# A change to a kernel

A Trainium2 kernel in raw Bass. Each change is traced through the code before it is run; then its result is given, and at the end why.

## The inputs

From the reference program:

~~~python
D_MODEL = 1024
BATCH = 1
SEQ = 256
DEPTH = 2
D_PLE = 256
HEAD_DIM = 64
FOX_WIDTH = D_MODEL // 2
FOX_HEADS = FOX_WIDTH // HEAD_DIM
HGRN_WIDTH = D_MODEL // 2
HGRN_HEADS = HGRN_WIDTH // HEAD_DIM
HGRN_KEY_DIM = HEAD_DIM
HGRN_VAL_DIM = HEAD_DIM
D_MIX = FOX_WIDTH + HGRN_WIDTH
IN_SPLIT_SIZES = (FOX_WIDTH, FOX_WIDTH, FOX_WIDTH, FOX_HEADS, HGRN_WIDTH, HGRN_WIDTH, HGRN_WIDTH, HGRN_WIDTH)
D_IN = sum(IN_SPLIT_SIZES)
IN_SPLIT_IDX = tuple(int(v) for v in np.cumsum(IN_SPLIT_SIZES)[:-1])
Q_BLOCK = 128
CHUNK = 64
D_FF = 2816
N_EXPERTS = 8
TOP_K = 2
D_EXPERT = 3584
N_DENSE = (DEPTH + 1) // 2
N_MOE = DEPTH // 2
EPS = 1e-6
kernel_name = "hybrid_fox_hgrn2_moe_ple_trunk"
_drawn_inputs = setup_inputs
def setup_inputs(seed: int = 0) -> dict:
    key = jax.random.key(seed)
    ks = jax.random.split(key, 21)
    def nrm(k, shape, scale):
        return jax.random.normal(k, shape, jnp.float32) * scale
    def gain(k, shape):
        return 1.0 + nrm(k, shape, 0.02)
    return {
        'x': nrm(ks[0], (BATCH, SEQ, D_MODEL), 1.0),
        'p': nrm(ks[1], (DEPTH, BATCH, SEQ, D_PLE), 1.0),
        'w_in': nrm(ks[2], (DEPTH, D_MODEL, D_IN), D_MODEL ** -0.5),
        'fox_gate_bias': 2.0 + nrm(ks[3], (DEPTH, FOX_HEADS), 0.5),
        'fox_out_gain': gain(ks[4], (DEPTH, FOX_WIDTH)),
        'hgrn_lb_logits': nrm(ks[5], (DEPTH, HGRN_WIDTH), 0.1),
        'hgrn_out_gain': gain(ks[6], (DEPTH, HGRN_WIDTH)),
        'w_out': nrm(ks[7], (DEPTH, D_MIX, D_MODEL), D_MIX ** -0.5),
        'mix_norm_gain': gain(ks[8], (DEPTH, D_MODEL)),
        'ffn_norm_gain': gain(ks[9], (DEPTH, D_MODEL)),
        'ple_norm_gain': gain(ks[10], (DEPTH, D_MODEL)),
        'w_ffn_gate': nrm(ks[11], (N_DENSE, D_MODEL, D_FF), D_MODEL ** -0.5),
        'w_ffn_up': nrm(ks[12], (N_DENSE, D_MODEL, D_FF), D_MODEL ** -0.5),
        'w_ffn_down': nrm(ks[13], (N_DENSE, D_FF, D_MODEL), D_FF ** -0.5),
        'w_router': nrm(ks[14], (N_MOE, D_MODEL, N_EXPERTS), D_MODEL ** -0.5),
        'w_exp_gate': nrm(ks[15], (N_MOE, N_EXPERTS, D_MODEL, D_EXPERT), D_MODEL ** -0.5),
        'w_exp_up': nrm(ks[16], (N_MOE, N_EXPERTS, D_MODEL, D_EXPERT), D_MODEL ** -0.5),
        'w_exp_down': nrm(ks[17], (N_MOE, N_EXPERTS, D_EXPERT, D_MODEL), D_EXPERT ** -0.5),
        'w_ple': nrm(ks[18], (DEPTH, D_PLE, D_MODEL), D_PLE ** -0.5),
        'w_ple_gate': nrm(ks[19], (DEPTH, D_MODEL, D_MODEL), D_MODEL ** -0.5),
        'final_norm_gain': gain(ks[20], (D_MODEL,)),
    }
def setup_inputs(seed=0):
    import zlib
    import numpy as np
    out = dict(_drawn_inputs(seed))
    spreads = {}
    factors = {'hgrn_out_gain': 4.846,
     'ple_norm_gain': 40.115,
     'final_norm_gain': 25.621,
     'ffn_norm_gain': 2.877,
     'fox_out_gain': 2.723}
    for name, (base, spread) in spreads.items():
        noise = np.random.default_rng([zlib.crc32(name.encode()), seed]).standard_normal(out[name].shape)
        drawn = base * np.exp(spread * noise) if base else spread * noise
        out[name] = __import__('jax').numpy.asarray(drawn.astype(out[name].dtype))
    for name, factor in factors.items():
        out[name] = (out[name] * factor).astype(out[name].dtype)
    return out
~~~

## The kernel

This version passes the check below. Parts that the changes do not touch are left out, as marked.

~~~python
from contextlib import ExitStack
import concourse.bass as bass
from concourse import mybir
P = 128
DEPTH = 2
SEQ = 256
TT = SEQ // P
D = 1024
KT = D // P
DPLE = 256
PKT = DPLE // P
HD = 64
NH = 8
W = NH * HD
NP = NH // 2
DIN = 7 * W + NH
DFF = 2816
NE = 8
DEX = 3584
NC = 512
HALF = KT // 2
CHUNK = HALF * NC
RAW = 7
# ... lines 24 to 28 left out
FIELDS = 7
ITEMS = NE + OVER
# ... lines 31 to 46 left out
ROW_NORM = lambda k: (k % 3) * DEPTH * KT + (k // 3) * KT
# ... lines 48 to 82 left out
TURN_NORM = [0, 2, 3, 4, 6, 7]
TURN_MIX = [1, 5]
MOE_NORM = 4
# ... lines 86 to 93 left out
def trunk(nc, x, p, w_in, fox_gate_bias, fox_out_gain, hgrn_lb_logits, hgrn_out_gain, w_out,
# ... lines 95 to 97 left out
    with ctx:
        def sb(name, shape, dt=F32):
            return ctx.enter_context(nc.sbuf_tensor(name, shape, dt))
        def sem(name):
            return ctx.enter_context(nc.semaphore(name))
        def sems(name, n):
            return [sem(f"{name}{i}") for i in range(n)]
        raw_at = (nc.sbuf_base + 31) // 32 * 32
        raw = sb("raw", [P, RAW, CHUNK])
# ... lines 107 to 109 left out
        un = sb("un", [P, TT, D])
        uTh = sb("uTh", [P, KT, SEQ], F32R)
        uTl = sb("uTl", [P, KT, SEQ], F32R)
        hTr_at = (nc.sbuf_base + 31) // 32 * 32
        hTr = sb("hTr", [P, 2, TT * NC], F32R)
# ... lines 115 to 118 left out
        vec = sb("vec", [P, P])
        rows = sb("rows", [P, P])
        ident = sb("ident", [P, P])
        masks = sb("masks", [P, NL, P])
        causal = sb("causal", [P, P])
        before = sb("before", [P, P])
# ... lines 125 to 129 left out
        bias = sb("bias", [P, DEPTH])
        wr = sb("wr", [P, KT, NE])
        iota = sb("iota", [P, P])
# ... lines 133 to 136 left out
        negc = sb("negc", [P, SEQ])
        fgt_at = (nc.sbuf_base + 31) // 32 * 32
        fgt = sb("fgt", [P, 2, SEQ])
        negr = nc.alloc_sbuf_tensor_at("negr", [P, 2, SEQ], F32R, offset=fgt_at)
        eps = sb("eps", [P, 1])
        small_fg = [fgt[:, i, :] for i in range(2)]
# ... lines 143 to 171 left out
        uT = region(10240, KT, SEQ)
# ... lines 173 to 175 left out
        def rounded(name, at, *shape):
            return nc.alloc_sbuf_tensor_at(name, [P, *shape], F32R, offset=work_at + 4 * at)
# ... lines 178 to 184 left out
        sel = region(2048, TT, P)
        xg = region(4096, D)
# ... lines 187 to 192 stand in the diff
        exhT = [[hTr[:, i, r * NC:(r + 1) * NC].rearrange("p (c n) -> p c n", c=4) for i in range(2)] for r in range(2)]
        fgain = region(9216, D)
        fout = region(1024, TT, D)
        psum = [ctx.enter_context(nc.psum_tensor(f"bank{i}", [P, NC], F32)) for i in range(8)]
        def bank(b, *shape):
            if len(shape) == 2:
                return psum[b][:, 0:shape[0] * shape[1]].rearrange("p (a b) -> p a b", a=shape[0])
            return psum[b][:, :]
        at = [0]
        tok = nc.dram_tensor("tok", [SEQ, D], F32).ap()
# ... lines 203 to 207 left out
        ssq, ms, ry, rt = stat(TT), stat(TT), stat(TT), stat(TT)
# ... lines 209 to 214 left out
        logit, top, topf = stat(2 * NE), stat(2 * NE), stat(2 * NE)
# ... lines 216 to 218 left out
        gdiff, gexp, g1, g2 = stat(TT), stat(TT), stat(TT), stat(TT)
        table = stat(FIELDS * NE).rearrange("p (a b) -> p a b", a=FIELDS)
        tprod = small[:, heads_at:heads_at + FIELDS * NE].rearrange("p (a b) -> p a b", a=FIELDS)
        items = stat(FIELDS * (ITEMS + 1)).rearrange("p (a b) -> p a b", a=FIELDS)
        over, nover, hot = stat(NE), stat(NE), stat(NE)
        iitem = stat(6)
# ... lines 225 to 231 left out
        lo_ready = sem("lo_ready")
        gainrow_in = sem("gainrow_in")
        tok_in, xg_in, scattered = sem("tok_in"), sem("xg_in"), sem("scattered")
        pool_turn = sem("pool_turn")
        yb_in = sems("yb_in", TT)
# ... lines 237 to 239 left out
        x_in = sems("x_in", TT)
# ... lines 241 to 243 left out
        wfg_in = sems("wfg_in", DEPTH)
        p_in = sems("p_in", DEPTH)
# ... lines 246 to 250 left out
        rows_known = sem("rows_known")
# ... lines 252 to 254 left out
        dchain = sem("dchain")
# ... lines 256 to 259 left out
        un_ready = sem("un_ready")
        uT_psum = sem("uT_psum")
        tmp_ready = sem("tmp_ready")
        uh_ready = sem("uh_ready")
        uT_ready = sem("uT_ready")
        first_out = sems("first_out", DEPTH)
        first_down = sem("first_down")
# ... lines 267 to 281 stand in the diff
        probs_ready = sems("probs_ready", DEPTH)
        pT_psum = sems("pT_psum", DEPTH)
        pT_ready = sems("pT_ready", DEPTH)
        hgrn_o = sems("hgrn_o", DEPTH)
        fox_o = sems("fox_o", DEPTH)
        hsq, hms, hln, hry = (sems(n, DEPTH) for n in ("hsq", "hms", "hln", "hry"))
        mix_ready = sems("mix_ready", DEPTH)
        ffsil, ffh_ready, ffT_ps, ffT_hi, ffT_ready = (sem(n) for n in ("ffsil", "ffh_ready", "ffT_ps", "ffT_hi", "ffT_ready"))
# ... lines 290 to 295 stand in the diff
        y_ready, hacc, mchain = (sem(n) for n in ("y_ready", "hacc", "mchain"))
        out_ready = sem("out_ready")
        part_sq, part_ms, last_gate = sem("part_sq"), sem("part_ms"), sem("last_gate")
        def rows_of(w2, k0, nk, c0, n):
            return w2[k0 * P:(k0 + nk) * P, c0:c0 + n].rearrange("(k p) n -> p k n", p=P)
# ... lines 301 to 452 left out
        def _(act):
# ... lines 454 to 466 left out
            def norm(k, t):
                nc.scalar.activation(un[:, t, :], h[:, t, :], ACT.Square, accum_out=ssq[:, t:t + 1]).then_inc(sq_done, 1)
                act.wait_ge(sq_done, k * TT + t + 1)
                nc.scalar.activation(ry[:, t:t + 1], ssq[:, t:t + 1], ACT.Sqrt, bias=eps[:, :], scale=1.0 / D).then_inc(ry_ready, 1)
# ... lines 471 to 479 left out
            def hi(n, i):
                s = NSTATIC + n
                act.wait_ge(*exp_filled(n, i))
                act.wait_ge(consumed, i * EXP_LOADS + (s - SPLIT + 1))
                nc.scalar.activation(whi[:, s % SPLIT, :], raw[:, s % RAW, :], ACT.Copy).then_inc(hi_a, 1)
# ... lines 485 to 489 left out
            def unit_exp(l, u):
# ... lines 491 to 495 left out
                for i, hd in enumerate(heads):
                    c = t * NH + hd
                    nc.scalar.activation(probs[u % 2][:, i * n:(i + 1) * n], bank(SBANK[u])[:, i * n:(i + 1) * n], ACT.Exp,
                                         bias=nmax[:, c:c + 1], accum_out=rsum[:, c:c + 1]).then_inc(probs_ready[l], 1)
            def pT_out(l, u):
                act.wait_ge(pT_psum[l], u + 1)
                nc.scalar.activation(probsT[u], bank(SBANK[u], 4, P), ACT.Copy).then_inc(pT_ready[l], 1)
# ... lines 503 to 505 left out
            def head_root(l, j):
                c = slice(j * NH, (j + 1) * NH)
                act.wait_ge(hms[l], j + 1)
                nc.scalar.activation(hy[:, c], hm[:, c], ACT.Ln).then_inc(hln[l], 1)
                act.wait_ge(hln[l], j + 1)
                nc.scalar.activation(hy[:, c], hy[:, c], ACT.Exp, scale=-0.5).then_inc(hry[l], 1)
            def head_hi(l, j):
                half, t = 1 - j // 2, j % 2
                act.wait_ge(tmp_ready, 4 * TURN_MIX[l] + j + 1)
                s = (slice(None), slice(4 * half, 4 * half + 4), slice(t * P, (t + 1) * P))
                nc.scalar.activation(uTh[s], uT[s], ACT.Copy).then_inc(uh_ready, 1)
            def mixer(l):
# ... lines 518 to 533 left out
                nc.scalar.preload_act_table_set("natural_log_exp_and_others")
                if l == 0:
# ... lines 536 to 550 stand in the diff
                        out_of(to[:, 2 * c:2 * c + 2, :], bank(u % 4, 2, SEQ), ACT.Copy, scale, consumed, first + u)
                        hi_upto(first + u + (4 if j == 0 and c == 0 else 5))
                for par in range(2):
                    act.wait_ge(lev[l], 2 * (STEPS - 1) + par + 1)
                    nc.scalar.activation(cross[:, par::2, :], bank(step_bank(STEPS - 1) + par, NP, P), ACT.Copy).then_inc(cross_ready[l], 1)
# ... lines 556 to 580 left out
                if l == 1:
                    act.dma_start(gainrow, ffn_norm_gain[1].rearrange("(a d) -> a d", a=1).to_broadcast([P, D])).then_inc(gainrow_in, 16)
# ... lines 583 to 595 left out
            def p_hi(l):
                act.wait_ge(pT_ps[l], 1)
                nc.scalar.activation(pT[0][:, :, :], bank(P_BANK[l], PKT, SEQ), ACT.Copy).then_inc(pT_hi[l], 1)
# ... lines 599 to 659 left out
            act.wait_ge(h_ready[2], 4)
# ... lines 661 to 668 left out
            act.wait_ge(h_ready[3], 2)
# ... lines 670 to 676 left out
            act.wait_ge(h_ready[3], 4)
# ... lines 678 to 680 left out
            def tokens_hi(i, q):
                act.wait_ge(xT_ps, i * 2 + (q + 1))
                nc.scalar.activation(uTeh[:, 4 * q:4 * q + 4, :], bank(TOKENS[q], 4, P), ACT.Copy).then_inc(euh_ready, 1)
            def last_hi(t):
                for q in range(2):
                    act.wait_ge(uT_psum, 4 * TURN_NORM[5] + 2 * t + q + 1)
                    s = slice(t * P, (t + 1) * P)
                    nc.scalar.activation(uTh[:, 4 * q:4 * q + 4, s], bank(4 + 2 * t + q, 4, P), ACT.Copy).then_inc(uh_ready, 1)
            def y_out(i):
                act.wait_ge(consumed, i * EXP_LOADS + (NSTATIC + EXP_LOADS))
# ... lines 691 to 717 stand in the diff
            def item(i, ahead):
                for n, (kind, r, hf) in enumerate(EXP_ORDER):
# ... lines 720 to 772 left out
        def _(dve):
            V = nc.vector
            chain = [0]
            def link(ins):
                chain[0] += 1
                ins.then_inc(dchain, 1)
                dve.wait_ge(dchain, chain[0])
# ... lines 780 to 785 left out
            def lo_part(n):
                return V.tensor_tensor(wlo[:, n % RAW, :], raw[:, n % RAW, :], whi[:, n % SPLIT, :].bitcast(F32),
                                       ALU.subtract).then_inc(lo_ready, 1)
# ... lines 789 to 793 left out
            def lo(n, i):
                dve.wait_ge(hi_a, i * EXP_LOADS + (NSTATIC + n + 1))
                lo_part(NSTATIC + n)
            def norm_root(k, t):
                c = slice(t, t + 1)
                dve.wait_ge(sq_done, k * TT + t + 1)
                V.tensor_scalar(ms[:, c], ssq[:, c], 1.0 / D, EPS, ALU.mult, ALU.add).then_inc(dchain, 1)
# ... lines 801 to 805 left out
            def norm(k, t):
                norm_root(k, t)
                normed(t)
            def normed(t):
                V.tensor_scalar(un[:, t, :], h[:, t, :], ry[:, t:t + 1], rt[:, t:t + 1], ALU.mult, ALU.mult).then_inc(un_ready, 1)
            def norm_gained(k, t, rows_in):
                norm_root(k, t)
# ... lines 813 to 822 stand in the diff
            def gained(turn, t, row):
                for q in range(2):
                    dve.wait_ge(uT_psum, 4 * turn + 2 * t + q + 1)
                    g = vec[:, row[q]:row[q] + 4].unsqueeze(2).to_broadcast([P, 4, P])
                    V.tensor_tensor(uT[:, 4 * q:4 * q + 4, t * P:(t + 1) * P], bank(4 + 2 * t + q, 4, P), g,
                                    ALU.mult).then_inc(tmp_ready, 1)
            def gains_rest(turn, t):
                for q in range(2):
                    s = (slice(None), slice(4 * q, 4 * q + 4), slice(t * P, (t + 1) * P))
                    dve.wait_ge(uh_ready, split_before(turn) + 2 * t + q + 1)
                    V.tensor_tensor(uTl[s], uT[s], uTh[s].bitcast(F32), ALU.subtract).then_inc(uT_ready, 1)
            def norm_rows(k):
                return [ROW_NORM(k), ROW_NORM(k) + 4]
            top2 = top.rearrange("p (t e) -> p t e", t=TT)
# ... lines 837 to 842 left out
            def rows_to_put(i):
# ... lines 844 to 848 left out
                V.scalar_tensor_tensor(put_row, row_sb, -2.0, unused, ALU.add, ALU.add).then_inc(put_ready, 1)
# ... lines 850 to 852 left out
            def choose_slots():
                for t in range(TT):
                    V.tensor_scalar(sel[:, t, :], iota[:, :], iitem[:, t:t + 1], None, ALU.is_equal).then_inc(sel_ready, 1)
# ... lines 856 to 862 stand in the diff
                V.tensor_scalar(oh1[:, c], iota[:, 0:NE], topf[:, t * NE:t * NE + 1], None, ALU.is_equal).then_inc(dchain, 1)
                chain[0] += 1
                link(V.tensor_scalar(oh2[:, c], iota[:, 0:NE], topf[:, t * NE + 1:t * NE + 2], None, ALU.is_equal))
            def add_to_h(t, n, of, ready):
                hv_ = h[:, t, n * NC:(n + 1) * NC]
                V.tensor_tensor(hv_, of, hv_, ALU.add).then_inc(ready, 1)
# ... lines 869 to 878 left out
            def mixer(l):
# ... lines 880 to 882 left out
                if l == 1:
                    for m in range(NP):
                        V.tensor_scalar(fT[:, m, :], fT[:, m, :], oml[:, l, m:m + 1], lb[:, l, m:m + 1], ALU.mult, ALU.add).then_inc(dchain, 1)
                        chain[0] += 1
                    for m in range(NP):
# ... lines 888 to 894 stand in the diff
                link(V.tensor_scalar(small_fg[0], bank(2)[:, 0:SEQ], bias[:, l:l + 1], None, ALU.add))
                link(V.tensor_scalar(small_fg[1], small_fg[0], -1.0, None, ALU.mult))
                V.tensor_tensor(small_fg[1], small_fg[1], small_fg[0], ALU.min).then_inc(fg_abs[l], 1)
# ... lines 898 to 901 left out
                lo_upto(first + 6)
# ... lines 903 to 909 stand in the diff
                def unit_max(u):
# ... lines 911 to 914 left out
                    cm = causal[:, :].unsqueeze(1).to_broadcast([P, len(heads), P])
# ... lines 916 to 927 left out
                def take(s):
# ... lines 929 to 931 left out
                    for par in range(2):
# ... lines 933 to 936 left out
                        else:
# ... lines 938 to 942 left out
                            of = bank(b + par)[:, 0:TT * NP * HD].rearrange("p (a b m) -> p a b m", a=TT * NP, m=m)
                            V.copy_predicated(to, mask, of).then_inc(lev_d[l], 1)
                def mean_square(j):
# ... lines 946 to 948 left out
                    if j >= 2:
# ... lines 950 to 952 left out
                        V.tensor_tensor(hm[:, c], hm[:, c], ht[:, c], ALU.add).then_inc(hms[l], 1)
                    else:
                        V.tensor_scalar(hm[:, c], hm[:, c], EPS, None, ALU.add).then_inc(hms[l], 1)
# ... lines 956 to 972 left out
                def head_gained(j):
                    half, t = 1 - j // 2, j % 2
                    row = (ROW_FOX if half == 0 else ROW_HGRN) + l * NP
                    dve.wait_ge(uT_psum, 4 * TURN_MIX[l] + j + 1)
                    g = vec[:, row:row + 4].unsqueeze(2).to_broadcast([P, 4, P])
                    V.tensor_tensor(uT[head_part(j)], bank((FOX_BANK if half == 0 else HGRN_BANK)[t], 4, P), g, ALU.mult).then_inc(tmp_ready, 1)
                def head_rest(j):
                    s = head_part(j)
# ... lines 981 to 988 stand in the diff
                if l == 0:
# ... lines 990 to 1044 left out
            def p_lo(l):
                dve.wait_ge(pT_hi[l], 1)
                V.tensor_tensor(pT[1][:, :, :], bank(P_BANK[l], PKT, SEQ), pT[0][:, :, :].bitcast(F32), ALU.subtract).then_inc(pT_rd[l], 1)
# ... lines 1048 to 1111 left out
            for t in range(TT):
                dve.wait_ge(ffT_hi, 2 * (FFR - 1) + t + 1)
                V.tensor_tensor(lastT[1][:, t, :, :], bank(2 + t, 4, P)[:, 0:2, :], lastT[0][:, t, :, :].bitcast(F32),
                                ALU.subtract).then_inc(ffT_ready, 1)
# ... lines 1116 to 1133 left out
            norm(3, 0)
            gains(TURN_NORM[3], 0, norm_rows(3))
            add_ple(0, 1, 0)
            lo_upto(pe0 + 6)
            add_ple(0, 1, 1)
# ... lines 1139 to 1167 stand in the diff
                chain[0] += 1
            dve.wait_ge(ranks, 1)
            dve.wait_ge(sel_count, 2)
            dve.wait_ge(dchain, chain[0])
# ... lines 1172 to 1181 stand in the diff
            V.tensor_copy(iitem[:, 0:4], table[:, 0:4, 0]).then_inc(first_rows, 1)
            def tokens_lo(i, q):
# ... lines 1184 to 1191 stand in the diff
                link(V.tensor_scalar(g1, gexp, 1.0, None, ALU.add))
                link(V.reciprocal(g1, g1))
                link(V.tensor_tensor(g2, gexp, g1, ALU.mult))
            def gates_of_tile(t):
                c = slice(t * NE, (t + 1) * NE)
                link(V.tensor_scalar(table[:, 4 + t, :], oh1[:, c], g1[:, t:t + 1], None, ALU.mult))
# ... lines 1198 to 1203 left out
            def table_piece(n):
# ... lines 1205 to 1214 left out
                elif n == OVER_AT + OVER:
                    link(V.tensor_scalar(items[:, 0:2, NE:ITEMS], items[:, 0:2, NE:ITEMS], -float(P), None, ALU.add))
                    V.tensor_copy(item_expert[:, 0:ITEMS], items[:, FIELDS - 1, 0:ITEMS]).then_inc(table_ready, 1)
            def select(i):
                V.tensor_scalar(iitem.unsqueeze(2), items[:, 0:6, bass.ds(i, 1)], 1.0, None, ALU.mult).then_inc(mchain, 1)
# ... lines 1220 to 1293 left out
            V.scalar_tensor_tensor(fout[:, 0, :], h[:, 0, :], ry[:, 0:1], fgain, ALU.mult, ALU.mult).then_inc(out_ready, 1)
            def gained_out(c0, n):
                V.tensor_tensor(fout[:, 1, c0:c0 + n], h[:, 1, c0:c0 + n], fgain[:, c0:c0 + n], ALU.mult).then_inc(dchain, 1)
                chain[0] += 1
            add_ple(1, 1, 0)
            dve.wait_ge(h_ready[6], 3)
            gained_out(0, NC)
            for j, (c0, n) in enumerate(LAST_PARTS):
# ... lines 1302 to 1304 left out
                V.tensor_tensor(h[:, 1, s], h[:, 1, s], prod[:, 1, s], ALU.add).then_inc(h_ready[6], 1)
                if j == 0:
                    dve.wait_ge(part_sq, 2)
                    link(V.tensor_tensor(ms_part, ssq_part[:, 0:1], ssq_part[:, 1:2], ALU.add))
                    V.tensor_scalar(ms_part, ms_part, 1.0 / D, EPS, ALU.mult, ALU.add).then_inc(part_ms, 1)
                dve.wait_ge(h_ready[6], 4 + j)
# ... lines 1311 to 1318 left out
            for c0 in (0, NC):
                v = fout[:, 1, c0:c0 + NC]
                V.tensor_scalar(v, v, ry[:, 1:2], rt[:, 1:2], ALU.mult, ALU.mult).then_inc(out_ready, 1)
        @block.tensor
        def _(pe):
            T = nc.tensor
# ... lines 1325 to 1334 stand in the diff
                T.matmul(o, sth, mvl, start=False, stop=False)
                return T.matmul(o, stl, mvh, start=False, stop=stop)
# ... lines 1337 to 1353 left out
            def mixer(l):
                unit = [0]
                def begin():
# ... lines 1357 to 1359 left out
                    elif u == 6:
                        pe.wait_ge(fg_abs[l], 1)
# ... lines 1362 to 1376 left out
                def quarter(name, b, t, hf):
# ... lines 1378 to 1380 left out
                    elif hf == 1:
                        last.then_inc(tile0_in[l], 1)
                def forget(c0, n):
                    pe.wait_ge(wfg_in[l], 32)
# ... lines 1385 to 1391 stand in the diff
                        pe.wait_ge(proj_a[l], 6)
                        if l == 1:
                            pe.wait_ge(key_ready, 1)
                    elif s >= 2:
# ... lines 1396 to 1418 left out
                def pair_logits(i):
                    if i == 0:
                        pe.wait_ge(consts, CONSTS)
                        pe.wait_ge(negc_ready[l], 1)
                        pe.wait_ge(proj_a[l], 10)
# ... lines 1424 to 1430 stand in the diff
                    t, _, some = UNITS[u0]
# ... lines 1432 to 1591 left out
                out_part(0, 0, 0)
                head_turn(3)
# ... lines 1594 to 1600 stand in the diff
                for t in range(TT):
                    for k in range(PKT):
                        last = T.transpose(bank(P_BANK[l], PKT, SEQ)[:, k, t * P:(t + 1) * P], pn[:, t, k * P:(k + 1) * P], ident[:, :])
                last.then_inc(pT_ps[l], 1)
# ... lines 1605 to 1614 left out
            def gated(l, chunk_in, turn_next):
# ... lines 1616 to 1624 left out
                for n, hf in QUARTERS[:2] if l == 1 else QUARTERS:
                    one_tile(bank(6 + n), chunk_in(1 + 2 * n + hf), 1, hf, HALF).then_inc(consumed, 1)
# ... lines 1627 to 1630 left out
            T.transpose(bank(0)[:, 0:GAINS], rows[0:GAINS, :], ident[0:GAINS, 0:GAINS]).then_inc(vec_T, 1)
# ... lines 1632 to 1703 left out
            pe.wait_ge(pT_rd[0], 1)
            for t in range(TT):
                embed(0, arrived(PLE0[0]), t)
            gated(0, lambda k: arrived(PLE0[k]), lambda: norm(3, 0))
# ... lines 1708 to 1741 stand in the diff
                for q in range(2):
                    for c in range(4):
# ... lines 1744 to 1763 stand in the diff
                    return parts(NSTATIC + n, k)
                def turn(r):
                    pe.wait_ge(exh_ready, i * EXR + (r + 1))
# ... lines 1767 to 1775 stand in the diff
                        if r == 0 and hf == 0:
                            pe.wait_ge(y_ready, i * 2 + 2)
# ... lines 1778 to 1784 left out
                    else:
                        if hf == 0 and r >= 2:
                            pe.wait_ge(exh_ready, i * EXR + (r - 1))
                        wh, wl = chunk_in(n, HALF)
                        for k in range(HALF):
                            kk = hf * HALF + k
                            last = product(bank((0 if kind == "g" else 2) + r % 2), uTeh[:, kk, :], uTel[:, kk, :],
                                           wh[:, k, :], wl[:, k, :], start=kk == 0, stop=kk == KT - 1)
                    last.then_inc(consumed, 1)
# ... lines 1794 to 1800 stand in the diff
                        turn(EXR - 1)
            def tail_in(k):
                pe.wait_ge(lo_ready, n_items * EXP_LOADS + (NSTATIC + k + 1))
                return parts(NSTATIC + k, PKT if k == 0 else HALF)
            pe.wait_ge(euh_ready, n_items * 2 + 2)
            pe.wait_ge(eul_ready, n_items * 2 + 2)
            pe.wait_ge(slot_ready, TT)
            for t in range(TT):
                for q in range(2):
                    if t == 0:
                        pe.wait_ge(y_ready, n_items * 2 + (1 + q))
                    T.matmul(bank(LAST_BANK[t][q]), slot_of[:, t, :], ysb[:, q * NC:(q + 1) * NC], start=True, stop=True).then_inc(last_y, 1)
            embed(1, tail_in(0), 0)
            norm(5, 0)
            embed(1, tail_in(0), 1)
            gated(1, tail_in, lambda: None)
            pe.wait_ge(ple_sig[1], 1)
            for j, (c0, n) in enumerate(LAST_PARTS):
# ... lines 1819 to 1828 left out
SBANK = [4, 5, 6, 7, 4, 5]
FOX_BANK = [6, 7]
# ... lines 1831 to 1837 stand in the diff
LAST_UP = EXP_ORDER.index(("u", EXR - 1, 1))
SELECT_AT = LAST_UP - 12
TOKENS = [7, 3]
# ... lines 1841 to 1867 left out
~~~

## The check

Each version is built for the chip and then run in the instruction-level simulator with its race detector on. The run must end, and the outputs must be finite and agree with the reference within bounds. A version can fail by a data race, a semaphore race, a deadlock, NaN or inf, wrong values, a read of memory that it has not written, or a refusal by the build. The simulator fills memory that was never written with NaN and refuses most reads of bytes that still belong to an earlier tile.

## Change 1, to the kernel above

~~~diff
--- before.py
+++ after.py
@@ -187,6 +187,8 @@
         ysb = region(5120, D)
         back = [region(6144, 2, D), region(10240, 2, D)]
         slot_of = region(2304, TT, P)
+        first_sel = rounded("first_sel", 2304, TT, P)
+        half_rows = [[hTr[:, i, :].rearrange("p (k n) -> p k n", k=KT), v[:, :, P:2 * P]] for i, v in enumerate((uTh, uTl))]
         zrow = region(8192, D)
         gainrow = region(8192, D)
         uTeh, uTel = uTh[:, :, 0:P], uTl[:, :, 0:P]
@@ -267,15 +269,16 @@
         first_gate = sems("first_gate", DEPTH)
         h_ready = {k: sem(f"h_ready{k}") for k in (1, 2, 3, 4, 6)}
         lb_max, lb_exp, lb_ready = sem("lb_max"), sem("lb_exp"), sem("lb_ready")
-        fgp = sems("fgp", DEPTH)
+        fgp = sem("fgp")
         proj_a = sems("proj_a", DEPTH)
         tile0_in = sems("tile0_in", DEPTH)
         key_ready = sem("key_ready")
-        fg_abs, fg_exp, fg_ln, negc_ready = (sems(n, DEPTH) for n in ("fg_abs", "fg_exp", "fg_ln", "negc_ready"))
+        fg_abs, negc_ready = (sems(n, DEPTH) for n in ("fg_abs", "negc_ready"))
+        fg_exp, fg_ln = sem("fg_exp"), sem("fg_ln")
         x_ready = sems("x_ready", DEPTH)
         lev = sems("lev", DEPTH)
         lev_d = sems("lev_d", DEPTH)
-        negh_ready, negl_ready = sems("negh_ready", DEPTH), sems("negl_ready", DEPTH)
+        negh_ready, negl_ready = sem("negh_ready"), sem("negl_ready")
         cross_ready = sems("cross_ready", DEPTH)
         logits = sems("logits", DEPTH)
         nmax_ready = sems("nmax_ready", DEPTH)
@@ -290,6 +293,7 @@
         pT_ps, pT_hi, pT_rd, ple_sig = (sems(n, DEPTH) for n in ("ppT_psum", "ppT_hi", "ppT_ready", "ple_sig"))
         rlog, rdiff, rexp, sel_count, ranks, table_ready = (sem(n) for n in ("rlog", "rdiff", "rexp", "sel_count", "ranks", "table_ready"))
         count_ready, first_rows = sem("count_ready"), sem("first_rows")
+        turned_q0, rows_hi, rows_lo, low_ps = (sem(n) for n in ("turned_q0", "rows_hi", "rows_lo", "low_ps"))
         sel_ready, row_ps, get_ready, put_ready, xT_ps, euh_ready, eul_ready = (sem(n) for n in (
             "sel_ready", "row_ps", "get_ready", "put_ready", "xT_ps", "euh_ready", "eul_ready"))
         exsil, exh_ready, exT_ps, exT_hi, exT_ready = (sem(n) for n in ("exsil", "exh_ready", "exT_ps", "exT_hi", "exT_ready"))
@@ -536,15 +540,15 @@
                     act.wait_ge(lb_max, 1)
                     nc.scalar.activation(lbb, lba, ACT.Exp).then_inc(lb_exp, 1)
                 act.wait_ge(fg_abs[l], 1)
-                nc.scalar.activation(small_fg[1], small_fg[1], ACT.Exp).then_inc(fg_exp[l], 1)
-                act.wait_ge(fg_exp[l], 1)
-                nc.scalar.activation(small_fg[1], small_fg[1], ACT.Ln, bias=1.0).then_inc(fg_ln[l], 1)
+                nc.scalar.activation(small_fg[1], small_fg[1], ACT.Exp).then_inc(fg_exp, 1)
+                act.wait_ge(fg_exp, l + 1)
+                nc.scalar.activation(small_fg[1], small_fg[1], ACT.Ln, bias=1.0).then_inc(fg_ln, 1)
                 hi_upto(first + 8)
                 if l == 0:
                     act.wait_ge(consts, CONSTS)
                     nc.scalar.activation(pickr[:, :, :], pick[:, :, :], ACT.Copy)
                 act.wait_ge(negc_ready[l], 1)
-                nc.scalar.activation(negr[:, 0, :], negc[:, :], ACT.Copy).then_inc(negh_ready[l], 1)
+                nc.scalar.activation(negr[:, 0, :], negc[:, :], ACT.Copy).then_inc(negh_ready, 1)
                 for j, (to, scale) in enumerate(((hqT, 1.0), (qT, HD ** -0.5), (kT, 1.0))):
                     for c in range(2):
                         u = 5 + 2 * j + c
@@ -691,27 +695,34 @@
                 act.wait_ge(scattered, i * 16 + 16)
                 for q in range(2):
                     nc.scalar.activation(ysb[:, q * NC:(q + 1) * NC], bank(5 + q), ACT.Copy).then_inc(y_ready, 1)
+            def hi_rows(t):
+                nc.scalar.activation(half_rows[0][t], un[:, t, :].rearrange("p (k n) -> p k n", k=KT), ACT.Copy).then_inc(rows_hi, 1)
             nc.scalar.preload_act_table(ACT.Sqrt)
             load_p(1)
-            for t in range(TT):
-                act.wait_ge(h_ready[4], 2 * t + 2)
-                norm(MOE_NORM, t)
-                if t == 1:
-                    p_hi(1)
-                hi(2 + t, 0)
-                act.wait_ge(un_ready, MOE_NORM * TT + t + 1)
-                if t == 0:
-                    act.dma_start(tok[0:P, :], un[:, 0, :]).then_inc(tok_in, 16)
+            act.wait_ge(h_ready[4], 2)
+            norm(MOE_NORM, 0)
+            act.wait_ge(un_ready, MOE_NORM * TT + 1)
+            act.dma_start(tok[0:P, :], un[:, 0, :]).then_inc(tok_in, 16)
+            hi_rows(0)
+            hi(2, 0)
+            act.wait_ge(h_ready[4], 4)
+            norm(MOE_NORM, 1)
+            act.wait_ge(uT_psum, 4 * TURN_NORM[MOE_NORM] + 3)
+            nc.scalar.activation(uT[:, 0:4, P:2 * P], bank(6, 4, P), ACT.Copy).then_inc(turned_q0, 1)
+            hi(3, 0)
+            act.wait_ge(un_ready, MOE_NORM * TT + 2)
+            hi_rows(1)
+            p_hi(1)
             nc.scalar.preload_act_table(ACT.Exp)
             act.dma_start(gainrow, ple_norm_gain[1].rearrange("(a d) -> a d", a=1).to_broadcast([P, D])).then_inc(gainrow_in, 16)
             act.dma_start(fgain, final_norm_gain.rearrange("(a d) -> a d", a=1).to_broadcast([P, D])).then_inc(fgain_in, 16)
             act.wait_ge(rdiff, 1)
             nc.scalar.activation(gexp, gdiff, ACT.Exp).then_inc(rexp, 1)
+            for q in range(2):
+                tokens_hi(0, q)
             act.wait_ge(scattered, 16)
             for q in range(2):
                 nc.scalar.activation(ysb[:, q * NC:(q + 1) * NC], ident[:, :].unsqueeze(1).to_broadcast([P, 4, P]), ACT.Copy).then_inc(y_ready, 1)
-            for q in range(2):
-                tokens_hi(0, q)
             act.wait_ge(count_ready, 2)
             n_items = act.value_load(item_expert[0:1, ITEMS:ITEMS + 1], min_val=NE, max_val=ITEMS)
             last_item = act.value_load(item_expert[0:1, ITEMS + 1:ITEMS + 2], min_val=NE - 1, max_val=ITEMS - 1)
@@ -813,10 +824,13 @@
                 link(V.tensor_tensor(ry[:, t:t + 1], ry[:, t:t + 1], rt[:, t:t + 1], ALU.mult))
                 dve.wait_ge(gainrow_in, 16 * rows_in)
                 V.scalar_tensor_tensor(un[:, t, :], h[:, t, :], ry[:, t:t + 1], gainrow, ALU.mult, ALU.mult).then_inc(un_ready, 1)
-            def ungained_turn(t):
-                for q in range(2):
-                    dve.wait_ge(uT_psum, 4 * TURN_NORM[MOE_NORM] + 2 * t + q + 1)
-                    V.tensor_copy(uT[:, 4 * q:4 * q + 4, t * P:(t + 1) * P], bank(4 + 2 * t + q, 4, P)).then_inc(tmp_ready, 1)
+            def raw_turn(t, q):
+                dve.wait_ge(uT_psum, 4 * TURN_NORM[MOE_NORM] + 2 * t + q + 1)
+                V.tensor_copy(uT[:, 4 * q:4 * q + 4, t * P:(t + 1) * P], bank(4 + 2 * t + q, 4, P)).then_inc(tmp_ready, 1)
+            def lo_rows(t, k0, k1):
+                dve.wait_ge(rows_hi, t + 1)
+                V.tensor_tensor(half_rows[1][t][:, k0:k1, :], un[:, t, k0 * P:k1 * P].rearrange("p (k n) -> p k n", n=P),
+                                half_rows[0][t][:, k0:k1, :].bitcast(F32), ALU.subtract).then_inc(rows_lo, 1)
             def gains(turn, t, row):
                 gained(turn, t, row)
                 gains_rest(turn, t)
@@ -856,7 +870,7 @@
             def choose(t):
                 c = slice(t * NE, (t + 1) * NE)
                 dve.wait_ge(rlog, t + 1)
-                link(V.tensor_copy(logit[:, c], bank(0)[:, c]))
+                link(V.tensor_copy(logit[:, c], bank(t)[:, 0:NE]))
                 link(V.max(top[:, c], logit[:, c]))
                 link(V.max_index(topi[:, c], top[:, c], logit[:, c]))
                 link(V.tensor_copy(topf[:, c], topi[:, c]))
@@ -888,7 +902,7 @@
                         V.tensor_scalar(keyT[:, m, :], keyT[:, m, :], oml[:, l, m:m + 1], None, ALU.mult).then_inc(
                             key_ready if m == NP - 1 else dchain, 1)
                         chain[0] += 0 if m == NP - 1 else 1
-                dve.wait_ge(fgp[l], 1)
+                dve.wait_ge(fgp, l + 1)
                 if l == 0:
                     dve.wait_ge(small_in, 48)
                     dve.wait_ge(zeroed, ZEROED)
@@ -903,7 +917,7 @@
                 for m in LEVELS[:-1]:
                     pair = spans[m].rearrange("p (b u) -> p b u", u=2)
                     link(V.tensor_tensor(spans[2 * m], pair[:, :, 0], pair[:, :, 1], ALU.mult))
-                dve.wait_ge(fg_ln[l], 1)
+                dve.wait_ge(fg_ln, l + 1)
                 link(V.scalar_tensor_tensor(small_fg[0], small_fg[0], 0.0, small_fg[1], ALU.min, ALU.subtract))
                 link(V.tensor_tensor_scan(small_fg[1], ones[:, :], small_fg[0], 0.0, ALU.mult, ALU.add))
                 V.tensor_scalar(negc[:, :], small_fg[1], -1.0, None, ALU.mult).then_inc(negc_ready[l], 1)
@@ -981,8 +995,8 @@
                     dve.wait_ge(uh_ready, split_before(TURN_MIX[l]) + j + 1)
                     V.tensor_tensor(uTl[s], uT[s], uTh[s].bitcast(F32), ALU.subtract).then_inc(uT_ready, 1)
                 lo_upto(first + 9)
-                dve.wait_ge(negh_ready[l], 1)
-                V.tensor_tensor(negr[:, 1, :], negc[:, :], negr[:, 0, :].bitcast(F32), ALU.subtract).then_inc(negl_ready[l], 1)
+                dve.wait_ge(negh_ready, l + 1)
+                V.tensor_tensor(negr[:, 1, :], negc[:, :], negr[:, 0, :].bitcast(F32), ALU.subtract).then_inc(negl_ready, 1)
                 dve.wait_ge(proj_a[l], 6)
                 V.tensor_tensor(qP, hqT, fT, ALU.mult).then_inc(x_ready[l], 1)
                 dve.wait_ge(x_ready[l], 1)
@@ -1139,29 +1153,33 @@
             norm(3, 1)
             gains(TURN_NORM[3], 1, norm_rows(3))
             mixer(1)
+            dve.wait_ge(rows_known, TT + 1)
+            router_gain = vec[:, ROW_NORM(MOE_NORM):ROW_NORM(MOE_NORM) + KT].unsqueeze(2).to_broadcast([P, KT, NE])
+            V.tensor_tensor(wr[:, :, :], wr[:, :, :], router_gain, ALU.mult).then_inc(dchain, 1)
+            V.tensor_copy(table[:, FIELDS - 1, :], iota[:, 0:NE]).then_inc(dchain, 1)
+            V.memset(iitem, 0.0).then_inc(dchain, 1)
+            V.memset(items, -1.0).then_inc(dchain, 1)
+            chain[0] += 4
+            dve.wait_ge(dchain, chain[0])
             for n in range(2):
                 dve.wait_ge(first_out[1], n + 1)
                 add_to_h(0, n, bank(2 * n), h_ready[4])
             norm_gained(MOE_NORM, 0, 1)
-            lo(2, 0)
-            ungained_turn(0)
+            raw_turn(0, 0)
+            raw_turn(0, 1)
+            lo_rows(0, 0, KT)
             dve.wait_ge(consumed, done(("out", 1, 0, 0)))
             add_to_h(1, 0, bank(1), h_ready[4])
             dve.wait_ge(consumed, done(("out", 1, 1, 0)))
             add_to_h(1, 1, bank(3), h_ready[4])
-            norm_gained(MOE_NORM, 1, 1)
             choose(0)
             V.tensor_tensor(selected[:, 0:NE], oh1[:, 0:NE], oh2[:, 0:NE], ALU.add).then_inc(sel_count, 1)
-            ungained_turn(1)
-            p_lo(1)
-            dve.wait_ge(rows_known, TT + 1)
-            V.tensor_copy(table[:, FIELDS - 1, :], iota[:, 0:NE]).then_inc(dchain, 1)
-            V.memset(iitem, 0.0).then_inc(dchain, 1)
-            V.memset(items, -1.0).then_inc(dchain, 1)
-            chain[0] += 3
+            raw_turn(1, 1)
+            norm_gained(MOE_NORM, 1, 1)
             choose(1)
             V.tensor_tensor(selected[:, NE:2 * NE], oh1[:, NE:2 * NE], oh2[:, NE:2 * NE], ALU.add).then_inc(sel_count, 1)
-            V.tensor_tensor(gdiff, top2[:, :, 1], top2[:, :, 0], ALU.subtract).then_inc(rdiff, 1)
+            link(V.tensor_tensor(gdiff, top2[:, :, 1], top2[:, :, 0], ALU.subtract))
+            V.tensor_tensor(gdiff, gdiff, ry, ALU.mult).then_inc(rdiff, 1)
             for t in range(TT):
                 c = slice(t * NE, (t + 1) * NE)
                 V.tensor_scalar(table[:, 2 + t, :], oh2[:, c], row_of[:, t:t + 1], None, ALU.add).then_inc(dchain, 1)
@@ -1172,10 +1190,13 @@
             ranked = table[:, 0:TT, :]
             link(V.scalar_tensor_tensor(ranked, bank(RANKS)[:, 0:TT * NE].rearrange("p (t e) -> p t e", t=TT), 1.0,
                                         selected.rearrange("p (t e) -> p t e", t=TT), ALU.add, ALU.mult))
+            for t in range(TT):
+                V.tensor_scalar(first_sel[:, t, 0:P], iota[:, 0:P], 1.0, table[:, t, 0:1], ALU.add, ALU.is_equal).then_inc(sel_ready, 1)
+            lo_rows(1, 0, HALF)
+            dve.wait_ge(sel_ready, TT)
             link(V.tensor_scalar(ranked, ranked, -1.0, None, ALU.add))
-            for t in range(TT):
-                V.tensor_scalar(sel[:, t, :], iota[:, :], table[:, t, 0:1], None, ALU.is_equal).then_inc(sel_ready, 1)
-            link(V.tensor_scalar(over, bank(RANKS)[:, 2 * NE:3 * NE], float(P), None, ALU.is_gt))
+            dve.wait_ge(ranks, 2)
+            link(V.tensor_scalar(over, bank(COUNTS)[:, 0:NE], float(P), None, ALU.is_gt))
             link(V.tensor_tensor_scan(nover, ones[:, 0:NE], over, 0.0, ALU.mult, ALU.add))
             for k in range(2):
                 V.tensor_scalar(item_expert[:, ITEMS + k:ITEMS + k + 1], nover[:, NE - 1:NE], float(NE - k), None, ALU.add).then_inc(count_ready, 1)
@@ -1184,8 +1205,12 @@
                 dve.wait_ge(euh_ready, i * 2 + (q + 1))
                 V.tensor_tensor(uTel[:, 4 * q:4 * q + 4, :], bank(TOKENS[q], 4, P), uTeh[:, 4 * q:4 * q + 4, :].bitcast(F32),
                                 ALU.subtract).then_inc(eul_ready, 1)
+            lo_rows(1, HALF, KT)
+            p_lo(1)
             for q in range(2):
-                tokens_lo(0, q)
+                dve.wait_ge(low_ps, q + 1)
+                V.tensor_copy(uTel[:, 4 * q:4 * q + 4, :], bank(FIRST_LOW[q], 4, P)).then_inc(eul_ready, 1)
+            lo(2, 0)
             lo(3, 0)
             def gates_known():
                 dve.wait_ge(rexp, 1)
@@ -1325,10 +1350,13 @@
             def norm(k, t):
                 pe.wait_ge(un_ready, k * TT + t + 1)
                 transposes(t)
-            def transposes(t):
+            def raw(t):
+                pe.wait_ge(h_ready[4], 2 * t + 2)
+                transposes(t, h)
+            def transposes(t, of=un):
                 for q in range(2):
                     for c in range(4):
-                        last = T.transpose(bank(4 + 2 * t + q, 4, P)[:, c, :], un[:, t, (4 * q + c) * P:(4 * q + c + 1) * P], ident[:, :])
+                        last = T.transpose(bank(4 + 2 * t + q, 4, P)[:, c, :], of[:, t, (4 * q + c) * P:(4 * q + c + 1) * P], ident[:, :])
                     last.then_inc(uT_psum, 1)
             def product(o, sth, stl, mvh, mvl, start, stop):
                 T.matmul(o, sth, mvh, start=start, stop=False)
@@ -1385,7 +1413,7 @@
                     for k in range(KT):
                         last = T.matmul(bank(2)[:, c0:c0 + n], wfg[:, k, :], uT[:, k, c0:c0 + n], start=k == 0, stop=k == KT - 1)
                     if c0 + n == SEQ:
-                        last.then_inc(fgp[l], 1)
+                        last.then_inc(fgp, 1)
                 def step(s):
                     b0 = step_bank(s)
                     if s == 0:
@@ -1424,7 +1452,7 @@
                         pe.wait_ge(lev_d[l], 2 * (STEPS - 1))
                     if i == 1:
                         pe.wait_ge(cross_ready[l], 2)
-                        pe.wait_ge(negl_ready[l], 1)
+                        pe.wait_ge(negl_ready, l + 1)
                     if i == 2:
                         pe.wait_ge(pT_ready[l], 2)
                     u0 = 2 * i
@@ -1594,7 +1622,10 @@
                 out_part(1, 0, 0)
                 out_part(0, 1, 1)
                 out_part(0, 0, 1)
-                norm(3 * l + 1, 0)
+                if l == 0:
+                    norm(1, 0)
+                else:
+                    raw(0)
                 out_part(1, 0, 1)
             def turn_p(l):
                 pe.wait_ge(p_in[l], 16)
@@ -1708,34 +1739,36 @@
             mixer(1)
             def warm(n):
                 for _ in range(n):
-                    T.transpose(bank(1)[:, 0:P], ident[:, :], ident[:, :])
+                    T.transpose(bank(2)[:, 0:P], ident[:, :], ident[:, :])
             pe.wait_ge(small_in, 48)
-            turn_p(1)
             def scores_of(t):
-                pe.wait_ge(tmp_ready, 4 * TURN_NORM[MOE_NORM] + 2 * t + 2)
                 for k in range(KT):
-                    last = T.matmul(bank(0)[:, t * NE:(t + 1) * NE], uT[:, k, t * P:(t + 1) * P], wr[:, k, :], start=k == 0, stop=k == KT - 1)
+                    if t == 1 and k == 0:
+                        pe.wait_ge(turned_q0, 1)
+                    elif t == 0 and k == 0:
+                        pe.wait_ge(tmp_ready, 4 * TURN_NORM[MOE_NORM] + 2)
+                    elif t == 1 and k == HALF:
+                        pe.wait_ge(tmp_ready, 4 * TURN_NORM[MOE_NORM] + 3)
+                    last = T.matmul(bank(t)[:, 0:NE], uT[:, k, t * P:(t + 1) * P], wr[:, k, :], start=k == 0, stop=k == KT - 1)
                 last.then_inc(rlog, 1)
             scores_of(0)
-            pe.wait_ge(h_ready[4], 4)
-            warm(14)
-            norm(MOE_NORM, 1)
+            raw(1)
+            warm(4)
+            scores_of(1)
             one = ones[:, 0:P]
             s0, s1 = selected[:, 0:NE], selected[:, NE:2 * NE]
-            warm(4)
-            scores_of(1)
             pe.wait_ge(sel_count, 1)
             T.matmul(bank(RANKS)[:, 0:NE], before[:, :], s0, start=True, stop=True)
-            warm(10)
+            T.matmul(bank(RANKS)[:, NE:2 * NE], one, s0, start=True, stop=False)
+            T.matmul(bank(COUNTS)[:, 0:NE], one, s0, start=True, stop=False)
+            turn_p(1)
             pe.wait_ge(sel_count, 2)
-            T.matmul(bank(RANKS)[:, NE:2 * NE], before[:, :], s1, start=True, stop=False)
-            T.matmul(bank(RANKS)[:, NE:2 * NE], one, s0, start=False, stop=True)
-            T.matmul(bank(RANKS)[:, 2 * NE:3 * NE], one, s0, start=True, stop=False)
-            T.matmul(bank(RANKS)[:, 2 * NE:3 * NE], one, s1, start=False, stop=True).then_inc(ranks, 1)
-            def rows_of_item(i, b):
+            T.matmul(bank(RANKS)[:, NE:2 * NE], before[:, :], s1, start=False, stop=True).then_inc(ranks, 1)
+            T.matmul(bank(COUNTS)[:, 0:NE], one, s1, start=False, stop=True).then_inc(ranks, 1)
+            def rows_of_item(i, b, s):
                 pe.wait_ge(sel_ready, i * 2 + 2)
                 for t in range(TT):
-                    last = T.matmul(bank(b)[:, 0:2], sel[:, t, :], iitem[:, 2 + t:5 + t:2], start=t == 0, stop=t == TT - 1)
+                    last = T.matmul(bank(b)[:, 0:2], s[:, t, :], iitem[:, 2 + t:5 + t:2], start=t == 0, stop=t == TT - 1)
                 last.then_inc(row_ps, 1)
             def turn_tokens(i):
                 pe.wait_ge(xg_in, i * 16)
@@ -1744,20 +1777,24 @@
                         k = 4 * q + c
                         last = T.transpose(bank(TOKENS[q], 4, P)[:, c, :], xg[:, k * P:(k + 1) * P], ident[:, :])
                     last.then_inc(xT_ps, 1)
-            warm(8)
+            def first_tokens(part, q, banks, done_):
+                for c in range(4):
+                    for t in range(TT):
+                        last = T.matmul(bank(banks[q], 4, P)[:, c, :], half_rows[part][t][:, 4 * q + c, :], first_sel[:, t, :], start=t == 0, stop=t == TT - 1)
+                last.then_inc(done_, 1)
             pe.wait_ge(sel_ready, 2)
-            for q in range(2):
-                for c in range(4):
-                    k = 4 * q + c
-                    for t in range(TT):
-                        last = T.matmul(bank(TOKENS[q], 4, P)[:, c, :], un[:, t, k * P:(k + 1) * P], sel[:, t, :], start=t == 0, stop=t == TT - 1)
-                last.then_inc(xT_ps, 1)
-            pe.wait_ge(first_rows, 1)
-            rows_of_item(0, RANKS_ROW)
-            pe.wait_ge(pT_rd[1], 1)
-            warm(8)
+            pe.wait_ge(rows_hi, 2)
+            first_tokens(0, 0, TOKENS, xT_ps)
+            first_tokens(0, 1, TOKENS, xT_ps)
+            pe.wait_ge(rows_lo, 2)
+            first_tokens(1, 0, FIRST_LOW, low_ps)
             pe.wait_ge(count_ready, 2)
             n_items = pe.value_load(item_expert[0:1, ITEMS:ITEMS + 1], min_val=NE, max_val=ITEMS)
+            pe.wait_ge(rows_lo, 3)
+            first_tokens(1, 1, FIRST_LOW, low_ps)
+            pe.wait_ge(pT_rd[1], 1)
+            pe.wait_ge(first_rows, 1)
+            rows_of_item(0, RANKS_ROW, first_sel.bitcast(F32))
             with pe.Fori(0, n_items) as i:
                 def chunk_in(n, k):
                     pe.wait_ge(lo_ready, i * EXP_LOADS + (NSTATIC + n + 1))
@@ -1767,9 +1804,10 @@
                     for c in range(4):
                         last = T.transpose(bank(4, 4, P)[:, c, :], exh[r % 2][:, c * P:(c + 1) * P], ident[:, :])
                     last.then_inc(exT_ps, 1)
-                pe.wait_ge(euh_ready, i * 2 + 2)
-                pe.wait_ge(eul_ready, i * 2 + 2)
                 for n, (kind, r, hf) in enumerate(EXP_ORDER):
+                    if n < 2:
+                        pe.wait_ge(euh_ready, i * 2 + (n + 1))
+                        pe.wait_ge(eul_ready, i * 2 + (n + 1))
                     if kind == "d":
                         if hf == 0:
                             pe.wait_ge(exT_ready, i * EXR + (r + 1))
@@ -1794,7 +1832,7 @@
                     if kind == "g" and hf == 0 and r >= 1:
                         turn(r - 1)
                     if n == SELECT_AT + 1:
-                        rows_of_item(i + 1, 7)
+                        rows_of_item(i + 1, 7, sel)
                     if n == LAST_UP:
                         turn_tokens(i + 1)
                     if n == LAST_UP + 1:
@@ -1831,7 +1869,9 @@
 HGRN_BANK = [3, 0]
 P_BANK = [0, 2]
 RANKS = 5
-RANKS_ROW = 6
+RANKS_ROW = 5
+COUNTS = 4
+FIRST_LOW = [6, 1]
 PUT_AT = 6
 GATES_AT = 9
 OVER_AT = 14
~~~

### Trace

1. The diff in order.
- New names: `first_sel` (F32R, work offset 2304, 256 words, same address as `slot_of`) and `half_rows` (views of `hTr`, `uTh`, `uTl`).
- Per-layer semaphores `fgp`, `fg_exp`, `fg_ln`, `negh_ready`, `negl_ready` become single ones. New ones are `turned_q0`, `rows_hi`, `rows_lo`, `low_ps`.
- ACT: `hi_rows`, unrolled MoE norms, a copy of bank 6 into `uT`, `p_hi(1)` later, `tokens_hi(0, q)` before the `scattered` wait.
- DVE: `raw_turn`, `lo_rows`, `choose` reads `bank(t)`, `wr` scaled by the gain, `gdiff` times `ry`, `first_sel`, over-counts from bank 4, low tokens copied from banks 6 and 1.
- PE: transposes of `h`, scores in banks 0 and 1, warm in bank 2, counts in bank 4, `turn_p(1)` later, `first_tokens`, split waits in the item loop.
- Constants: `RANKS_ROW` 5, `COUNTS` 4, `FIRST_LOW` [6, 1].

2. Merged semaphores. PE increments `fgp` once per mixer and DVE waits for `l + 1`: 1, then 2. `fg_exp`, `fg_ln` and `negh_ready` come from ACT only, `negl_ready` from DVE only, one per layer. Each has one incrementing engine and rising thresholds, so no mixed increments meet a wait.

3. Router arithmetic. The logits are now h·(gain·wr), without 1/rms. Is the choice the same? 1/rms is positive per token, so top-2 order holds. The gate needs the scaled difference: `gdiff * ry`. In `norm_gained` the line `ry * rt` makes `ry` the factor that multiplies `h`, so it is 1/rms, and both tiles have run. `ROW_NORM(4)` = 1·16 + 1·8 = 24, the second-layer row of the k%3 = 1 gain, with `vec` column 24+k matching `wr[:, k, :]`. DVE waited for `small_in` 48 in mixer 0, the same count PE takes before using `wr`. Four `dchain` increments match `chain[0] += 4`, and DVE waits before `raw_turn`, whose `tmp_ready` PE awaits, so `wr` is ordered.

4. Turn counts. `TURN_NORM[4]` = 6, base 24. `raw(0)` takes `uT_psum` to 26 and `raw(1)` to 28. DVE waits 25, 26, 28; ACT waits 27. The next turn's base 28 is kept. `tmp_ready` now rises by three, 25, 26, 27; PE waits 26 and, at k = 4, 27, while k = 0..3 of tile 1 rest on `turned_q0` from ACT. The later printed `last_hi` uses `uT_psum`, not `tmp_ready`, so the missing fourth increment strands nothing printed.

5. Banks around the router. Bank 0 is rewritten after `h_ready[4]` 2, taken in `raw(0)`; DVE read banks 0 and 2 before that. Bank 1 is written by `scores_of(1)` after `h_ready[4]` 4, past DVE's add from bank 1. Warm and `turn_p(1)` use bank 2, whose DVE read ended at count 2. Bank 6 is read by ACT while DVE reads bank 7: different banks. Bank 4 and 5 readers end at `tmp_ready` 26, before the rank matmuls.

6. Rank groups. In bank 5, columns 0:8 finish, then `start=True` on 8:16 clears the bits; the Trainium skill's PSUM page says only bits are cleared, so columns 0:8 keep their data. Nothing else enters bank 5 before `before · s1` accumulates on 8:16. Bank 4 holds one group, interrupted only by transposes in bank 2. DVE reads bank 5 after `ranks` 1 while PE may write bank 4: no shared bank. Bank 4 is read after `ranks` 2. Columns 8:16 get one·s0 + before·s1, as before.

7. `first_sel`. `ranked` is (rank+1)·selected. The test `iota + 1 == ranked` gives slot = rank, and an unselected token has 0, never matched. DVE waits `sel_ready` 2 before subtracting 1, and the subtract is linked. `rows_of_item(0, …, first_sel.bitcast(F32))` pairs fp32 with fp32 `iitem`, after `first_rows`. Whether `bitcast` is accepted on the handle rather than on a slice is not printed; nothing shown refuses it.

8. `half_rows`. `hTr[:, i, :]` has 1024 = 8·128 words; the other half is columns 128:256 of `uTh` or `uTl`. Do pending out-projections still read those columns? ACT writes `uTh[:, :, P:2P]` after `h_ready[4]` 4, which DVE gives after the `consumed` counts of both tile 1 outputs. DVE writes `uTl` later still. `tokens_hi` and the low copies write columns 0:128, disjoint. In the loop `exhT` rewrites `hTr` only after `exT_ps`, which PE issues after `first_tokens`, and matmuls complete in order. `hTr` in the dense stage is long past.

9. Reads of `half_rows`. High: PE waits `rows_hi` 2. Low q = 0 needs blocks 0:4 of both tiles: `rows_lo` 2. Low q = 1 waits 3. The stationary slice is tokens × 128 features, the moving one tokens × slots, so the output is features × slots, the layout of `uTeh`. One-hot 1.0 times rounded values returns them, and the second `Copy` into `uTeh` changes nothing. The low half is un − hi, rounded as before.

10. Could the new order deadlock? DVE: `choose(0)` needs `scores_of(0)`, which needs only `tmp_ready` 26. `raw_turn(1, 1)` needs `raw(1)`. `choose(1)` needs `turned_q0`, which ACT gives after its tile 1 square and root, none waiting for DVE beyond `h_ready`. `lo_rows(1, …)` needs `hi_rows(1)`, needing `un_ready` 10, already given. `p_hi(1)` needs `turn_p(1)`, which PE runs after `sel_count` 1. DVE's wait on `low_ps` 2 needs PE past `count_ready` 2 and `rows_lo` 3, both given earlier by DVE. PE's wait on `pT_rd[1]` comes after `low_ps` 2 and needs `p_lo(1)`, placed before DVE's `low_ps` wait. No cycle closes.

11. Moved and lost waits. `lo(2, 0)` follows the token copies, but PE needs it only at n = 2. The `gainrow` reload still follows ACT's wait for `un_ready` 10, past DVE's last read. `tokens_hi(0, q)` no longer follows `scattered`; it writes `uTeh`, not `ysb`.

12. Loop entry. n = 0 waits `euh_ready` and `eul_ready` at 2i+1, n = 1 at 2i+2. Blocks 4..7 are needed at hf = 1, no earlier than n = 1. Bank 1 (FIRST_LOW) is rewritten at r = 1 and bank 3 likewise, after n = 1. Bank 2 is guarded by `pT_rd[1]`. Bank 4 turns come after `count_ready`.

13. Bank 5 as `RANKS_ROW`: PE writes it after `first_rows`, past DVE's rank read. Its own row read lies in omitted DVE lines, as does the write of `slot_of` over `first_sel`; both hang on `row_ps`. The down pass writing bank 5 waits for `exT_ready` from DVE. Those lines are left out and not guessed.

14. `rows_known` is awaited earlier by DVE; its increments are left out too, and nothing printed ties them to the later DVE work.

15. Weighing: every printed access has an ordering line. The riskiest new access is ACT and DVE overwriting columns 128:256 of `uTh` and `uTl`, closed by `h_ready[4]` 4 behind the `consumed` waits. Residual doubt is the alias of `first_sel` and the handle's bitcast. A pass is expected.

Verdict before the run: it passes the check (chance of passing: 76 in 100).

### Result

The version passed the check. It also gave the right result on a Trainium2 chip.

## Why change 1 passed

A near version failed with a data race:

~~~text
PsumBankConflict: PSUM bank conflict (core 0): PE WRITE(bank2) and the earlier DVE READ(bank2) both use PSUM bank 2, partitions 0-31, and nothing orders them: the earlier instruction is DVE instruction #460 and engine PE is only synchronized with DVE instructions through #459.
Prior Instruction I-3238 : DVE TensorTensor wait:S[ppT_hi1]>=1 out=[dt.float32r@pT1_56_set:[[512, 128], [1, 512]]] in=[dt.float32@bank2_set:[[512, 128], [1, 512]], dt.float32@pT0_55_set:[[512, 128], [1, 512]]] op=AluOpType.subtract  update:S[ppT_ready1]++1
[cut]
~~~

From that version to this one:

~~~diff
--- before.py
+++ after.py
@@ -713,4 +713,5 @@
             act.wait_ge(un_ready, MOE_NORM * TT + 2)
             hi_rows(1)
+            p_hi(1)
             nc.scalar.preload_act_table(ACT.Exp)
             act.dma_start(gainrow, ple_norm_gain[1].rearrange("(a d) -> a d", a=1).to_broadcast([P, D])).then_inc(gainrow_in, 16)
@@ -720,5 +721,4 @@
             for q in range(2):
                 tokens_hi(0, q)
-            p_hi(1)
             act.wait_ge(scattered, 16)
             for q in range(2):
@@ -1207,9 +1207,9 @@
                                 ALU.subtract).then_inc(eul_ready, 1)
             lo_rows(1, HALF, KT)
+            p_lo(1)
             for q in range(2):
                 dve.wait_ge(low_ps, q + 1)
                 V.tensor_copy(uTel[:, 4 * q:4 * q + 4, :], bank(FIRST_LOW[q], 4, P)).then_inc(eul_ready, 1)
             lo(2, 0)
-            p_lo(1)
             lo(3, 0)
             def gates_known():
@@ -1793,4 +1793,5 @@
             pe.wait_ge(rows_lo, 3)
             first_tokens(1, 1, FIRST_LOW, low_ps)
+            pe.wait_ge(pT_rd[1], 1)
             pe.wait_ge(first_rows, 1)
             rows_of_item(0, RANKS_ROW, first_sel.bitcast(F32))
@@ -1848,5 +1849,4 @@
                         pe.wait_ge(y_ready, n_items * 2 + (1 + q))
                     T.matmul(bank(LAST_BANK[t][q]), slot_of[:, t, :], ysb[:, q * NC:(q + 1) * NC], start=True, stop=True).then_inc(last_y, 1)
-            pe.wait_ge(pT_rd[1], 1)
             embed(1, tail_in(0), 0)
             norm(5, 0)
~~~

The easiest place to break was PSUM bank 2, `P_BANK[1]`. After the change `turn_p(1)` writes it late, behind the rank and count matmuls of `s0` and ahead of those of `s1`. ACT's `p_hi(1)` and DVE's `p_lo(1)` then read it, and inside the item loop PE writes it again as an up bank: `bank((0 if kind == "g" else 2) + r % 2)` with r = 0.

One line that keeps this right is `pe.wait_ge(pT_rd[1], 1)` before `rows_of_item(0, ...)` and so before `pe.Fori`. `p_lo(1)` increments `pT_rd[1]` after its own wait on `pT_hi[1]`, so the one wait covers both readers.

In the near version that wait stood after the loop, before `embed(1, tail_in(0), 0)`, and `p_lo(1)` came after `lo(2, 0)`. The message names DVE's subtract reading bank 2 with `update:S[ppT_ready1]++1`, which is `pT_rd[1]`. It says PE is synchronized only through DVE instruction #459, one short of #460. The PE write is cut from the message; it is likely the first up product. The deciding rule comes from the message: a PE write and an earlier DVE read of one PSUM bank need an order. The Trainium skill's PSUM page says such accesses collide when they overlap in time. This version also passed on the chip.

The trace in hindsight. The forecast was right. Step 12 decided it, in one clause: "Bank 2 is guarded by `pT_rd[1]`"; step 10 shows that wait closes no cycle. Step 15 instead calls the `uTh`/`uTl` columns the riskiest access.

Step 4 holds: "The next turn's base 28 is kept" speaks of `uT_psum`, and the step itself says that `tmp_ready` ends at 27.

Step 5 holds: "DVE read banks 0 and 2 before that" is right, and `tmp_ready` 26, where the bank 4 and 5 readers end, is the wait PE takes in `scores_of(0)`.

Step 6 has one false clause: bank 4's group is "interrupted only by transposes in bank 2". The matmul of `before` with `s1` into bank 5 also runs between its two matmuls. It is in another bank, so the conclusion stands.

The pass settles the `bitcast` doubt and the `slot_of` alias. Steps 13 and 14 rested on left-out lines.

To carry over. When a change moves a PSUM bank's write and its readers later, find the bank's next writer, here in the loop that follows, and check that its engine waits for the last reader before that write.
